# A change to a kernel

A Trainium2 kernel in raw Bass. Each change is traced through the code before it is run; then its result is given, and at the end why.

## The inputs

From the reference program:

~~~python
D_MODEL = 1024
BATCH = 1
SEQ = 512
DEPTH = 2
N_MIXERS = 2
EPS = 1e-6
NEG_INF = -1e30
HG_HEADS = 8
HG_DK = 128
HG_DV = D_MODEL // HG_HEADS
HG_CHUNK = 64
NSA_HEADS = 16
NSA_KV = 4
NSA_GROUP = NSA_HEADS // NSA_KV
NSA_HD = D_MODEL // NSA_HEADS
CMP_LEN = 32
CMP_STRIDE = 16
SEL_LEN = 64
SEL_TOPK = 16
WINDOW = 512
Q_BLOCK = 32
FORCED_SCORE = 1e4
D_FF = 2816
CONV_W = 3
DEPTH_2 = 1
FFN_RES_WEIGHT = 0.5
CONV_DIM = D_MODEL
CONV_K = 3
GLA_HEADS = 4
GLA_DK = D_MODEL // 2 // GLA_HEADS
GLA_DV = D_MODEL // GLA_HEADS
GLA_QK = GLA_HEADS * GLA_DK
GLA_V = GLA_HEADS * GLA_DV
GATE_RANK = 16
GATE_TAU = 16.0
CHUNK = 64
IN_SIZES = (CONV_DIM, CONV_DIM, CONV_DIM, GLA_QK, GLA_QK, GLA_V, GATE_RANK, GLA_V, D_MODEL, D_MODEL)
IN_COLS = sum(IN_SIZES)
SPLIT_POINTS = tuple(int(s) for s in np.cumsum(IN_SIZES)[:-1])
_drawn_inputs = setup_inputs
def setup_inputs(seed=0):
    out = dict(first_inputs(seed))
    for name, value in second_inputs(seed + 1).items():
        if name != "x":
            out[name + "_2"] = value
    return out
def setup_inputs(seed=0):
    import zlib
    import numpy as np
    out = dict(_drawn_inputs(seed))
    spreads = {}
    factors = {'norm_mix': 4.277,
     'norm_ffn': 4.864,
     'hg_gnorm': 8.0,
     'nsa_cmp_pe': 4.323,
     'ffn_conv_b': 7.454,
     'norm_ffn1_g_2': 5.104,
     'norm_mix_g_2': 2.9,
     'gate_b_2': 4.664,
     'gla_norm_g_2': 96.659,
     'norm_ffn2_g_2': 36.008,
     'final_norm_g_2': 20.286}
    for name, (base, spread) in spreads.items():
        noise = np.random.default_rng([zlib.crc32(name.encode()), seed]).standard_normal(out[name].shape)
        drawn = base * np.exp(spread * noise) if base else spread * noise
        out[name] = __import__('jax').numpy.asarray(drawn.astype(out[name].dtype))
    for name, factor in factors.items():
        out[name] = (out[name] * factor).astype(out[name].dtype)
    return out
~~~

## The kernel

This version passes the check below. Parts that the changes do not touch are left out, as marked.

~~~python
import numpy as np
import concourse.bass as bass
from concourse import mybir
from contextlib import ExitStack
ALU = mybir.AluOpType
ACT = mybir.ActivationFunctionType
F32 = mybir.dt.float32
F32R = mybir.dt.float32r
U32 = mybir.dt.uint32
AX = mybir.AxisListType
P = 128
T = 512
D = 1024
KT = D // P
FF = 2816
FT = FF // P
UNIT = 1024
# ... lines 18 to 20 left out
CHUNK = 64
NCHUNK = T // CHUNK
NSA_HEADS, NSA_GROUPS, HD = 16, 4, 64
CMP_LEN, CMP_STRIDE = 32, 16
NCMP = (T - CMP_LEN) // CMP_STRIDE + 1
NC2 = NCMP + NCMP % 2
MASKED = 1e30
KB = 1024
FULL = slice(0, T)
HALVES = (slice(0, T // 2), slice(T // 2, T))
COLS = {}
def _columns():
    at = 0
# ... lines 34 to 41 left out
NCOLS = _columns()
# ... lines 43 to 49 left out
    def up(self, *key):
        self.count += 1
        self.points[key] = self.count
        return self.sem
    def also(self, *key):
        self.points[key] = self.count
# ... lines 56 to 59 left out
class Queue:
    def __init__(self, eng):
        self.eng, self.seen = eng, {}
    def wait_ge(self, sem, value):
        if value > self.seen.get(sem.name, 0):
            self.seen[sem.name] = value
            self.eng.wait_ge(sem, value)
class Dry:
    def __getattr__(self, name):
        return self
    def __call__(self, *args, **kw):
# ... lines 71 to 77 stand in the diff
        return b
class Walk:
    def __init__(self):
        self.u, self.n, self.taken, self.sums = 0, 0, 0, []
class Head:
    pass
def stream_plan():
    ada = [[("a", "ada", (l, g, kp), UNIT) for g in range(12) for kp in range(4)] for l in range(2)]
    def fm(name, tiles):
        return [("w", name, (n,), UNIT) for n in tiles]
    def mix(main, extra):
        out, e = [], 0
        for i, u in enumerate(main):
            out.append(u)
            want = (i + 1) * len(extra) // len(main)
            out += extra[e:want]
            e = want
        return out
# ... lines 96 to 99 left out
    def up(name):
        return fm(name, [t for j in range(FT) for t in (j, FT + j)])
# ... lines 102 to 110 stand in the diff
    plan += up("up1") + down("down1")
    plan += up("bup1") + down("bdown1")
# ... lines 113 to 125 left out
OFF_Q = [0, 128, 384, 768]
NSA_STEPS = [(pair, half, 4 * (2 * (pair // 4) + half) + pair % 4) for pair in range(8) for half in range(2)]
K_CHUNKS = [(k0, min(8, FT - k0)) for k0 in range(0, FT, 8)]
def build(nc, dram):
    plan = stream_plan()
    units = [u for u, entry in enumerate(plan) if entry[0] == "w"]
    n_w = len(units)
    with ExitStack() as ctx:
# ... lines 134 to 136 left out
        def mark(name):
            m = Mark(sem(name))
            marks.append(m)
            return m
        filled = mark("psum_filled")
        weights_hi, weights_lo = mark("weights_hi"), mark("weights_lo")
        ada_added, mod_made = mark("ada_added"), mark("mod_made")
        constants, start_act, start_vec = mark("constants"), mark("start_act"), mark("start_vec")
# ... lines 145 to 159 left out
        h_hi = perm("h_hi", [P, KT, T], F32R)
        h_lo = perm("h_lo", [P, KT, T], F32R)
# ... lines 162 to 168 left out
        mod = perm("mod", [P, 2, 48], F32)
        gain = perm("gain", [P, KT], F32)
        ones = perm("ones", [P, P], F32)
        mean_d = perm("mean_d", [P, P], F32)
        ident = perm("ident", [P, P], F32)
        c_act = perm("c_act", [P, KT], F32)
        eps = cols[:, NCOLS:NCOLS + 1]
        table_probe = cols[:, NCOLS + 1:NCOLS + 2]
        lb = perm("lb", [P, 8], F32)
        one_m_lb = perm("one_m_lb", [P, 8], F32)
        arena = top[0]
        ends = [arena]
        def at(name, offset, shape, dt=F32):
            size = int(np.prod(shape[1:])) * 4
            ends.append(arena + offset + size)
            return nc.alloc_sbuf_tensor_at(name, shape, dt, offset=arena + offset)
        psum = [ctx.enter_context(nc.psum_tensor(f"bank{i}", [P, T], F32))[:, :] for i in range(8)]
        def col(name, i=0, n=1):
            a, _ = COLS[name]
            return cols[:, a + i:a + i + n]
        place, emptied = {}, {}
        def bank(*key):
            return psum[place.get(key, 0)]
# ... lines 192 to 198 left out
                return dram[name][index[0], :, index[1] * P:index[1] * P + n]
            return dram[name][index[0], index[1]]
# ... lines 201 to 208 stand in the diff
                self.act, self.vec, self.pool = mark(f"{tag}_act"), mark(f"{tag}_vec"), mark(f"{tag}_pool")
                o = [base]
                def take(name, shape, dt=F32):
                    size = int(np.prod(shape[1:])) * 4
                    t = at(f"{tag}_{name}", o[0], shape, dt)
                    o[0] += (size + 31) // 32 * 32
                    return t
# ... lines 216 to 225 left out
                self.rstd = take("rstd", [P, T])
                self.mask = take("mask", [P, 4 * CHUNK], U32)
# ... lines 228 to 240 stand in the diff
        first_rstd = at("first_rstd", 94 * KB, [P, T])
        nsa_o = at("nsa_o", 0, [P, 8, T])
# ... lines 243 to 256 left out
        def little(name, shape, dt=F32):
# ... lines 258 to 297 left out
        def stage(name, chunks, scale, norm, weight=None):
# ... lines 299 to 301 left out
        HG_OUT = stage("hg_out", [(0, KT)], lambda n: mod[:, 0, 16 + n:17 + n], 1)
# ... lines 303 to 311 left out
        def tensor_program(e):
# ... lines 313 to 322 stand in the diff
                return psum[b]
# ... lines 324 to 330 stand in the diff
                        m = e.matmul(out[:, i:i + 1], ada_acc[a][:, i * P:(i + 1) * P], ones[:, 0:1], start=True, stop=True)
                    m.then_inc(filled.up("mod", l, g), 1)
# ... lines 333 to 344 left out
            def take(*names):
                q = walk.taken
                follow(q + (len(names) if rest[0] is not None else 4))
                for i, n in enumerate(names):
                    assert plan[units[q + i]][1:3] == n, (plan[units[q + i]], n)
                walk.taken += len(names)
                return list(range(q, q + len(names)))
# ... lines 352 to 361 stand in the diff
                        hi, lo = w_hi[q % SPLIT_SLOTS], w_lo[q % SPLIT_SLOTS]
                        w.wait_ge(*weights_lo(q))
                        w.wait_ge(*ready(k))
# ... lines 365 to 370 left out
            def mean_of_squares(norm, half, which=0):
# ... lines 372 to 377 left out
                w.wait_ge(*norm_act("square", norm, KT - 1, which, half))
                e.matmul(out, mean_d[:, :], square_slots[which][(KT - 1) % 2][:, tokens], start=False,
                         stop=True).then_inc(filled.up("mean", norm, half, which), 1)
            def means(norm, half):
                if NORMS[norm][3]:
                    mean_of_squares(norm, half, 1)
# ... lines 384 to 390 stand in the diff
                    multiply(outs, qs, FULL, src, ready, 0, KT, True, True, names)
                elif rest[0] is not None:
# ... lines 393 to 397 left out
                    multiply(outs, qs, HALVES[1], (h_hi, h_lo), h_made(norm, 1), 0, KT, True, True, names)
                    filled.also("h_read", norm)
# ... lines 400 to 406 stand in the diff
                    q, = take((name, (group, kp)))
                    hi, lo = w_hi[q % SPLIT_SLOTS], w_lo[q % SPLIT_SLOTS]
                    w.wait_ge(*weights_lo(q))
                    for tok in range(4):
# ... lines 411 to 415 left out
                        for j in range(2):
                            k = 2 * kp + j
                            ws = slice(j * T, (j + 1) * T)
                            w.wait_ge(*norm_vec("h", norm, k, 0 if tok < 2 else 1))
# ... lines 420 to 422 left out
                        if kp == 3 or tok == 3:
                            m.then_inc(filled.up(name, group, tok) if kp == 3 else filled.up("part", q), 1)
# ... lines 425 to 436 stand in the diff
                        whole = k0 + nk == end
# ... lines 438 to 440 left out
                outs = [open_bank(G, s.name, n, half) for half in range(2)]
# ... lines 442 to 493 left out
            def output(s, h, d, v, v0):
# ... lines 495 to 499 left out
                for i in range(4):
                    e.matmul(out[:, i * P:(i + 1) * P], v[:, i, v0 + d * P:v0 + (d + 1) * P], sc[:, i, :], start=True, stop=False)
                    for c in range(max(2 * i, 1), 2 * i + 2):
                        cs = slice(c * CHUNK, (c + 1) * CHUNK)
# ... lines 504 to 508 left out
                    mean_of_squares(0, 2)
# ... lines 510 to 534 stand in the diff
            hi, lo = w_hi[q % SPLIT_SLOTS], w_lo[q % SPLIT_SLOTS]
            out = open_bank(G, "nsa_gate", 0)
            w.wait_ge(*weights_lo(q))
            for tok in range(4):
                c = slice(tok * P, (tok + 1) * P)
                for k in range(KT):
                    ws = slice(48 * k, 48 * k + 48)
                    to = out[:, 48 * tok:48 * tok + 48]
# ... lines 543 to 597 left out
                w.wait_ge(*nsa_vec("keys", tile))
# ... lines 599 to 725 left out
        def scalar_program(e):
# ... lines 727 to 739 left out
            def split_to(to):
                while walk.n < min(to, n_w):
                    step()
            def take(n=1):
                split_to(walk.taken + (n if rest[0] is not None else 4))
                walk.taken += n
# ... lines 746 to 841 left out
            def keys_copy(s, h):
                w.wait_ge(*filled(s.tag, "kst", h))
                e.activation(s.kst[:, :, :].rearrange("p a b -> p (a b)"), bank(s.tag, "kst", h),
                             ACT.Copy).then_inc(s.act.up("kst", h), 1)
                emptied[s.tag, "kst", h] = s.act("kst", h)
# ... lines 847 to 859 left out
            def attention_rms(s, h):
                w.wait_ge(*filled(s.tag, "mean", h))
                if h >= 1:
                    w.wait_ge(*s.vec("normed", h - 1))
                e.activation(s.rstd[:, :], bank(s.tag, "mean", h), ACT.Ln, bias=eps[:, 0:1]).then_inc(s.act.up("ln", h), 1)
                emptied[s.tag, "mean", h] = s.act("ln", h)
                w.wait_ge(*s.act("ln", h))
                e.activation(s.rstd[:, :], s.rstd[:, :], ACT.Exp, scale=-0.5).then_inc(s.act.up("rstd", h), 1)
# ... lines 868 to 872 left out
            for k in range(KT):
                if k >= 2:
                    w.wait_ge(*norm_pool("sum", 0, 0, k - 2))
                e.activation(square_slots[0][k % 2], x[:, k, :], ACT.Square).then_inc(norm_act.up("square", 0, k, 0, 2), 1)
# ... lines 877 to 880 left out
            for g in range(2):
                for kp in range(4):
# ... lines 883 to 938 stand in the diff
            for kp in range(4):
# ... lines 940 to 942 left out
            for tok in range(4):
                src = bank("nsa_v", 0, tok).rearrange("p (g d) -> p g d", d=HD)
# ... lines 945 to 959 left out
                        e.activation(k2[rows, par, br, 0, :], src, ACT.Copy).then_inc(nsa_act.up("keys", tile, par, rows.start), 1)
# ... lines 961 to 1163 left out
        def vector_program(e):
# ... lines 1165 to 1167 left out
            def fold(keep=0):
                while len(walk.sums) > keep:
                    l, g = walk.sums.pop(0)
                    w.wait_ge(*filled("mod", l, g))
                    w.wait_ge(cols_landed, 16)
                    e.tensor_tensor(mod[:, l, 4 * g:4 * g + 4], bank("mod", l, g)[:, 0:4], col("ada_b", 48 * l + 4 * g, 4),
                                    ALU.add).then_inc(mod_made.up(l, g), 1)
                    emptied["mod", l, g] = mod_made(l, g)
# ... lines 1176 to 1200 left out
                            e.tensor_scalar(acc, ws, c_act[:, 0:1], None, ALU.mult).then_inc(ada_added.up(l, g, kp, "first"), 1)
# ... lines 1202 to 1213 left out
            def split_to(to):
                while walk.n < min(to, n_w):
                    step()
            def take(n=1):
                split_to(walk.taken + (n if rest[0] is not None else 4))
                walk.taken += n
# ... lines 1220 to 1246 left out
                e.tensor_tensor(r, r1, bank("mean", norm, half, 1)[:, 0:T // 2], ALU.mult).then_inc(norm_vec.up("var1", norm, half), 1)
# ... lines 1248 to 1356 left out
            def mask_scores(s, h):
                sc = s.sc[h % s.n_sc]
                w.wait_ge(*filled(s.tag, "scores", h))
                w.wait_ge(*s.pool("sc_zero"))
                if h >= s.n_sc:
                    w.wait_ge(*filled(s.tag, "o", h - s.n_sc, s.dv // P - 1))
                for i in range(2):
                    half = slice(64 * i, 64 * i + 64)
                    m, src = (a[half, 0:4 * CHUNK].rearrange("p (c t) -> p c t", t=CHUNK) for a in (s.mask, bank(s.tag, "scores", h)))
                    e.copy_predicated(sc[half, :, half], m, src).then_inc(s.vec.up("masked" if i else "masked0", h), 1)
                emptied[s.tag, "scores", h] = s.vec("masked", h)
            def running_sum(s, h, out, logs):
                w.wait_ge(*s.pool("const"))
                e.tensor_tensor_scan(out, s.reset[:, :], logs, 0.0, ALU.mult, ALU.add).then_inc(s.vec.up("sum", h), 1)
# ... lines 1371 to 1384 left out
            def weigh(s, h, q, k):
                nb = s.nb
                kd, qd, qi, dec = s.kd[h % 2], s.qd[h % 2], s.qi[h % 2], s.dec[h % 2]
                ends_ = qi[:, :].rearrange("p (c s) -> p c s", s=CHUNK)[:, :, CHUNK - 1:CHUNK]
                w.wait_ge(*s.act("qi", h))
                if h >= 2:
# ... lines 1391 to 1400 stand in the diff
                w.wait_ge(*s.act("q", h))
                e.tensor_tensor(qd[:, :], qd[:, :], q, ALU.mult).then_inc(s.vec.up("qd", h), 1)
            def state_chain(s, h):
                dv = s.dv
                per = 2 * (T // dv)
                st, dec = s.st, s.dec[h % 2]
# ... lines 1407 to 1423 left out
            def mask_made(s):
                m = s.mask[:, :]
                w.wait_ge(*s.pool("mask"))
                e.tensor_copy(m.rearrange("p (c t) -> p c t", t=CHUNK), s.sc[0][:, :, 0:CHUNK]).then_inc(s.vec.up("mask"), 1)
            w.wait_ge(cols_landed, 16)
            e.tensor_tensor(lb[:, :], col("hg_lb", 0, 8), col("hg_lb", 8, 8), ALU.subtract).then_inc(start_vec.up("lb"), 1)
            w.wait_ge(*start_act("lb"))
            e.tensor_scalar(one_m_lb[:, :], lb[:, :], -1.0, 1.0, ALU.mult, ALU.add).then_inc(start_vec.up("one_m_lb"), 1)
            while walk.u < 17:
# ... lines 1433 to 1487 stand in the diff
                take()
# ... lines 1489 to 1491 left out
            for tok in range(4):
                src = bank("nsa_v", 0, tok).rearrange("p (g d) -> p g d", d=HD)
# ... lines 1494 to 1503 left out
                w.wait_ge(*nsa_act("keys", tile, 1, 64))
# ... lines 1505 to 1508 left out
                                        ALU.subtract).then_inc(nsa_vec.up("keys", tile), 1)
# ... lines 1510 to 1600 left out
                        e.tensor_scalar(dst, dst, sums[late % 2][:, 1, i:i + 1], None, ALU.mult).then_inc(nsa_vec.up("gated", late), 1)
# ... lines 1602 to 1625 left out
                e.tensor_tensor(no_lo[:, i, :], nsa_o[:, i, :], no_hi[:, i, :].bitcast(F32), ALU.subtract).then_inc(nsa_vec.up("split", i), 1)
# ... lines 1627 to 1668 left out
                e.tensor_scalar(t, t, 1.0 / 16.0, None, ALU.mult).then_inc(gla.vec.up("log", h), 1)
# ... lines 1670 to 1680 left out
                    e.tensor_tensor(o, o, gla_r[(2 * h + i) % 4][:, :], ALU.mult).then_inc(gla.vec.up("gated", 2 * h + i), 1)
# ... lines 1682 to 1715 left out
                e.tensor_tensor(g_lo[:, i, :], gla_o[:, i, :], g_hi[:, i, :].bitcast(F32), ALU.subtract).then_inc(gla.vec.up("split", i), 1)
# ... lines 1717 to 1733 left out
        def gpsimd_program(e):
# ... lines 1735 to 1743 left out
                            e.tensor_scalar(ssum, slot, 1.0, None, ALU.mult).then_inc(norm_pool.up("sum", norm, which, 0), 1)
                        else:
                            w.wait_ge(*norm_pool("sum", norm, which, k - 1))
                            e.tensor_tensor(ssum, ssum, slot, ALU.add).then_inc(norm_pool.up("sum", norm, which, k), 1)
# ... lines 1748 to 1764 left out
            def exponents(s, h, b):
# ... lines 1766 to 1771 left out
                e.tensor_tensor(ks[:, :].rearrange("p (c s) -> p c s", s=CHUNK),
                                chunks[:, :, CHUNK - 1:CHUNK].to_broadcast([P, NCHUNK, CHUNK]), chunks,
                                ALU.subtract).then_inc(s.pool.up("ks_diff", h), 1)
                if nb > 1:
                    w.wait_ge(*s.vec("kd_diff", h))
                    e.affine_select(out=kd[:, :, :, :], in_=kd[:, :, :, :], compare_op=ALU.is_ge, fill=-1.0e4, base=bs - 1,
                                    pattern=[[0, NCHUNK], [bs, nb], [-1, CHUNK]],
                                    channel_multiplier=0).then_inc(s.pool.up("kd_masked", h), 1)
# ... lines 1780 to 1786 stand in the diff
                w.wait_ge(*s.vec("dec", h))
                e.tensor_tensor(qi, qi, q, ALU.mult).then_inc(s.pool.up("qi", h), 1)
# ... lines 1789 to 1792 left out
            e.memset(ones[:, :], 1.0).then_inc(constants.up("ones"), 1)
            w.wait_ge(*constants("ones"))
# ... lines 1795 to 1804 stand in the diff
            e.iota(dist[:, :], pattern=[[-1, T]], base=384, channel_multiplier=1,
                   allow_small_or_imprecise_dtypes=True).then_inc(nsa_pool.up("iota"), 1)
            w.wait_ge(*nsa_pool("iota"))
            e.affine_select(out=dist[:, :], in_=dist[:, :], compare_op=ALU.is_ge, fill=MASKED, base=384, pattern=[[-1, T]],
                            channel_multiplier=1).then_inc(nsa_pool.up("dist"), 1)
# ... lines 1810 to 1830 left out
                    e.tensor_scalar(bias_h[n % 2][:, :], dist[:, :], -slope / scale, None, ALU.mult).then_inc(nsa_pool.up("bias", n), 1)
# ... lines 1832 to 1835 left out
                        e.tensor_scalar(dst, dst, sums[late % 2][:, 2, i:i + 1], None, ALU.mult).then_inc(nsa_pool.up("gated", late), 1)
# ... lines 1837 to 1909 left out
    hg, nsa, b_in = a["hg_w_in"][0], a["nsa_w_in"][0], a["w_in_2"][0]
# ... lines 1911 to 1928 left out
    ada = a["ada_w"].reshape(2, 4, 2, P, 12, T).transpose(0, 4, 1, 3, 2, 5)
# ... lines 1930 to 1933 left out
        "hg_q": _tiles(hg[:, 0:D]), "hg_f": _tiles(hg[:, D:2 * D]), "hg_v": _wide(hg[:, 2 * D:3 * D]),
        "hg_g": _tiles(hg[:, 3 * D:4 * D]), "hg_out": _tiles(a["hg_w_out"][0]),
# ... lines 1936 to 1958 left out
~~~

## The check

Each version is built for the chip and then run in the instruction-level simulator with its race detector on. The run must end, and the outputs must be finite and agree with the reference within bounds. A version can fail by a data race, a semaphore race, a deadlock, NaN or inf, wrong values, a read of memory that it has not written, or a refusal by the build. The simulator fills memory that was never written with NaN and refuses most reads of bytes that still belong to an earlier tile.

## Change 1, to the kernel above

~~~diff
--- before.py
+++ after.py
@@ -71,7 +71,7 @@
         return self
 class Ring:
     def __init__(self, banks):
-        self.banks, self.at, self.holder = banks, 0, {}
+        self.banks, self.at = banks, 0
     def next(self):
         b = self.banks[self.at % len(self.banks)]
         self.at += 1
@@ -102,9 +102,9 @@
     heads = [u for h in range(8) for name in ("hg_f", "hg_q", "hg_g") for u in fm(name, [h])]
     values = tm("hg_v", range(2))
     plan = ada[0][:15] + values[:1] + ada[0][15:16] + values[1:4]
-    plan += mix(values[4:] + heads, ada[0][16:]) + fm("hg_out", range(8))
+    plan += mix(values[4:], ada[0][16:22]) + mix(heads, ada[0][22:40]) + fm("hg_out", range(8))
     ffn0 = up("up0") + down("down0")
-    plan += mix(ffn0[:-8], ada[1]) + ffn0[-8:]
+    plan += mix(ffn0[:-8], ada[0][40:] + ada[1]) + ffn0[-8:]
     plan += tm("nsa_v", range(1)) + [("w", "nsa_gate", (0,), 8 * 48)]
     plan += fm("nsa_kv", (0, 1, 2, 3, 4, 6)) + fm("nsa_q", range(4)) + fm("nsa_kv", (5, 7)) + fm("nsa_q", range(4, 8))
     plan += fm("nsa_out", range(8))
@@ -201,8 +201,28 @@
         square_slots = ((hh32[:, 6, :], hh32[:, 7, :]), (hh32[:, 2, :], hh32[:, 3, :]))
         square_sums = (hh32[:, 5, :], hh32[:, 4, :])
         rstd = hl32[:, 7, :]
-        hg_o = at("hg_o", 0, [P, 8, T])
-        hg_v = at("hg_v_tm", 16 * KB, [P, 4, D])
+        hg_act, hg_vec, hg_pool = mark("hg_act"), mark("hg_vec"), mark("hg_pool")
+        HG_SQUARES = (16, 32, 64)
+        hg_at = [0]
+        def hg_take(name, shape, dt=F32):
+            t = at(f"hg_{name}", hg_at[0], shape, dt)
+            hg_at[0] += (int(np.prod(shape[1:])) * 4 + 31) // 32 * 32
+            return t
+        on_hi, on_lo = hg_take("on_hi", [P, 8, T], F32R), hg_take("on_lo", [P, 8, T], F32R)
+        hg_v = hg_take("v_tm", [P, 4, D])
+        hg_e = hg_take("e", [P, 8, T])
+        hg_kq = hg_take("kq", [P, 2, T])
+        hg_b, hg_f = hg_take("b", [P, T]), hg_take("f", [P, T])
+        hg_sq, hg_rstd, hg_ot = hg_take("sq", [P, T]), hg_take("rstd", [P, T]), hg_take("ot", [P, T])
+        hg_g = [hg_take(f"g{i}", [P, T]) for i in range(2)]
+        hg_kst, hg_sc, hg_st = hg_take("kst", [P, 4, P]), hg_take("sc", [P, 4, P]), hg_take("st", [P, 3, P])
+        hg_dec = [hg_take(f"dec{i}", [P, 4]) for i in range(2)]
+        hg_mask, hg_reset = hg_take("mask", [P, T], U32), hg_take("reset", [P, T])
+        hg_mean = hg_take("mean", [P, P])
+        hg_ks, hg_qi = hg_e[:, 5, :], [hg_e[:, 6 + i, :] for i in range(2)]
+        def halves_of(t, first, second, span):
+            n = int(np.prod(t.shape[1:]))
+            return bass.AP(tensor=t, offset=first, ap=[[n, P], [span, T // span], [second - first + span // 2, 2], [1, span // 2]])
         class Gated:
             def __init__(self, tag, base, dv, block):
                 self.tag, self.dv, self.block, self.nb = tag, dv, block, CHUNK // block
@@ -228,13 +248,6 @@
                 self.mean = take("mean", [P, P])
                 self.reset = take("reset", [P, T])
                 self.end = o[0]
-        hg = Gated("hg", 32 * KB, P, 16)
-        hg_b = [at(f"hg_b{i}", hg.end + 2 * KB * i, [P, T]) for i in range(2)]
-        hg_k = [at(f"hg_k{i}", hg.end + 2 * KB * (2 + i), [P, T]) for i in range(2)]
-        hg_q = at("hg_q", hg.end + 8 * KB, [P, T])
-        hg_g = [at(f"hg_g{i}", hg.end + 2 * KB * (5 + i), [P, T]) for i in range(3)]
-        on_hi = at("hg_on_hi", 16 * KB, [P, 8, T], F32R)
-        on_lo = at("hg_on_lo", 32 * KB, [P, 8, T], F32R)
         mid_hi = at("mid_hi", 0, [P, FT, T], F32R)
         mid_lo = at("mid_lo", 44 * KB, [P, FT, T], F32R)
         act_sb = [at(f"act{i}", (88 + 2 * i) * KB, [P, T]) for i in range(3)]
@@ -313,10 +326,11 @@
             w = Queue(e)
             walk = Walk()
             G, S, O = Ring(range(4)), Ring(range(4, 7)), Ring([7])
-            rest = [None]
+            holder = {}
+            rest, mod_ring = [None], [S]
             def open_bank(ring, *key):
                 b = ring.next()
-                before, ring.holder[b] = ring.holder.get(b), key
+                before, holder[b] = holder.get(b), key
                 place[key] = b
                 if before in emptied:
                     w.wait_ge(*emptied[before])
@@ -324,7 +338,7 @@
             def fold(keep=0):
                 while len(walk.sums) > keep:
                     l, g, a = walk.sums.pop(0)
-                    out = open_bank(S, "mod", l, g)
+                    out = open_bank(mod_ring[0], "mod", l, g)
                     w.wait_ge(*ada_added(l, g, 3))
                     w.wait_ge(*constants("ones"))
                     for i in range(4):
@@ -352,10 +366,10 @@
             def follow_ahead(n):
                 for _ in range(2):
                     follow(min(walk.n + 1, walk.taken - n + 4))
-            def multiply(outs, qs, tokens, src, ready, k0, nk, first, last, keys, between=None):
+            def multiply(outs, qs, tokens, src, ready, k0, nk, first, last, keys, between=None, w0=0):
                 for i in range(nk):
                     k = k0 + i
-                    ws = slice(i * P, (i + 1) * P)
+                    ws = slice((w0 + i) * P, (w0 + i + 1) * P)
                     if between is not None and i == between[0]:
                         between[1]()
                     for out, q, key in zip(outs, qs, keys):
@@ -384,7 +398,7 @@
                 mean_of_squares(norm, half, 0)
             def h_made(norm, half):
                 return lambda k: norm_vec("h", norm, k, half)
-            def products(norm, names, src=None, ready=None):
+            def products(norm, names, src=None, ready=None, folds=True):
                 qs = take(*((n, (i,)) for n, i in names))
                 outs = [open_bank(G, n, i) for n, i in names]
                 if src is not None:
@@ -400,7 +414,8 @@
                 else:
                     multiply(outs, qs, FULL, (h_hi, h_lo), h_made(norm, 1), 0, KT, True, True, names)
                     filled.also("h_read", norm)
-                fold()
+                if folds:
+                    fold()
             def token_products(norm, name, group):
                 outs = [open_bank(G, name, group, tok) for tok in range(4)]
                 for kp in range(4):
@@ -425,12 +440,12 @@
                     filled.also("unit", q)
                     filled.also("h_read", norm)
                     fold()
-            def add_to_x(s, src, ready):
+            def add_to_x(s, src, ready, begin=0):
                 n_chunks = len(s.chunks)
                 end = s.chunks[-1][0] + s.chunks[-1][1]
                 def unit(n, *chunks):
                     return take(*((s.name, (n, k0) if n_chunks > 1 else (n,)) for k0, nk in chunks))
-                for n in range(KT - 1):
+                for n in range(begin, KT - 1):
                     out = open_bank(G, s.name, n)
                     for k0, nk in s.chunks:
                         q, = unit(n, (k0, nk))
@@ -510,25 +525,91 @@
             fold()
             for g in range(2):
                 token_products(0, "hg_v", g)
-            for h in range(10):
-                if 1 <= h < 9:
-                    scores(hg, h - 1)
-                if h < 8:
-                    products(0, [("hg_f", h)])
+            HG, HS = Ring(range(3)), S
+            mod_ring[0] = Ring([3])
+            def hg_product(name, h, folds=False):
+                q, = take((name, (h,)))
+                out = open_bank(HG, name, h)
+                multiply([out], [q], FULL, (h_hi, h_lo), h_made(0, 1), 0, KT, True, True, [(name, h)])
+                filled.also("h_read", 0)
+                if folds:
+                    fold()
+            def hg_scores(h):
+                out = open_bank(HS, "hg_scores", h)
+                w.wait_ge(*hg_vec("weighed", h))
+                for c in range(4):
+                    cs = slice(c * P, (c + 1) * P)
+                    e.matmul(out[:, cs], hg_e[:, 0, cs], hg_e[:, 1, cs], start=True, stop=True)
+                for c in range(4):
+                    for i, half in reversed(list(enumerate(HG_SQUARES))):
+                        for a in range(0, P, 2 * half):
+                            keys = slice(c * P + a, c * P + a + half)
+                            queries = slice(c * P + a + half, c * P + a + 2 * half)
+                            m = e.matmul(out[a:a + half, queries], hg_e[:, 2 + i, keys], hg_e[:, 2 + i, queries], start=True, stop=True)
+                m.then_inc(filled.up("hg_scores", h), 1)
+                out = open_bank(HS, "hg_kst", h)
+                w.wait_ge(*constants("ident"))
+                for c in range(4):
+                    cs = slice(c * P, (c + 1) * P)
+                    m = e.transpose(out[:, cs], hg_ks[:, cs], ident[:, :])
+                m.then_inc(filled.up("hg_kst", h), 1)
+            def hg_states(h):
+                out = open_bank(HS, "hg_states", h)
+                w.wait_ge(*hg_act("kst", h))
+                w.wait_ge(*hg_act("v", 1, 3))
+                for c in range(3):
+                    m = e.matmul(out[:, c * P:(c + 1) * P], hg_kst[:, c, :], hg_v[:, c, h * P:(h + 1) * P], start=True, stop=True)
+                m.then_inc(filled.up("hg_states", h), 1)
+            def hg_output(h):
+                out = open_bank(O, "hg_o", h)
+                w.wait_ge(*hg_vec("masked", h))
+                w.wait_ge(*hg_vec("states", h))
+                for c in range(4):
+                    cs = slice(c * P, (c + 1) * P)
+                    m = e.matmul(out[:, cs], hg_v[:, c, h * P:(h + 1) * P], hg_sc[:, c, :], start=True, stop=c == 0)
+                    if c > 0:
+                        m = e.matmul(out[:, cs], hg_st[:, c - 1, :], hg_qi[h % 2][:, cs], start=False, stop=True)
+                m.then_inc(filled.up("hg_o", h), 1)
+            def hg_mean_of_squares(h):
+                out = open_bank(HS, "hg_mean", h)
+                w.wait_ge(*hg_act("square", h))
+                w.wait_ge(*hg_pool("const"))
+                e.matmul(out, hg_mean[:, :], hg_sq[:, :], start=True, stop=True).then_inc(filled.up("hg_mean", h), 1)
+            for h in range(8):
+                hg_product("hg_f", h, folds=True)
                 if h >= 2:
-                    out = open_bank(S, "hg", "mean", h - 2)
-                    w.wait_ge(*hg.act("square", h - 2))
-                    w.wait_ge(*hg.pool("const"))
-                    e.matmul(out, hg.mean[:, :], hg.sq[0][:, :], start=True, stop=True).then_inc(filled.up("hg", "mean", h - 2), 1)
-                if 1 <= h < 9:
-                    states(hg, h - 1, hg_v, (h - 1) * P, hg.act("v", 1, 3))
-                if h < 8:
-                    products(0, [("hg_q", h)])
-                if 1 <= h < 9:
-                    output(hg, h - 1, 0, hg_v, (h - 1) * P)
-                if h < 8:
-                    products(0, [("hg_g", h)])
-            add_to_x(HG_OUT, (on_hi, on_lo), lambda k: hg.vec("split", k))
+                    hg_mean_of_squares(h - 2)
+                if h >= 1:
+                    hg_scores(h - 1)
+                hg_product("hg_q", h)
+                if h >= 1:
+                    hg_states(h - 1)
+                hg_product("hg_g", h)
+                if h >= 1:
+                    hg_output(h - 1)
+            qs = take(*(("hg_out", (n,)) for n in range(4)))
+            outs = [open_bank(G, "hg_out", n) for n in range(3)]
+            def out_part(n, k0, nk):
+                last = k0 + nk == KT
+                multiply([outs[n]], [qs[n]], FULL, (on_hi, on_lo), lambda k: hg_vec("split", k), k0, nk, k0 == 0, last,
+                         [("hg_out", n) if last else ("part", qs[n], k0)], w0=k0)
+            out_part(0, 0, 6)
+            fold()
+            mod_ring[0] = S
+            hg_mean_of_squares(6)
+            hg_scores(7)
+            out_part(1, 0, 6)
+            hg_states(7)
+            out_part(2, 0, 6)
+            hg_output(7)
+            outs.append(open_bank(G, "hg_out", 3))
+            out_part(3, 0, 6)
+            hg_mean_of_squares(7)
+            for n in range(4):
+                out_part(n, 6, 1)
+            for n in range(4):
+                out_part(n, 7, 1)
+            add_to_x(HG_OUT, (on_hi, on_lo), lambda k: hg_vec("split", k), begin=4)
             ffn(0)
             token_products(2, "nsa_v", 0)
             q, = take(("nsa_gate", (0,)))
@@ -883,56 +964,82 @@
                     take()
                 for tok in range(4):
                     w.wait_ge(*filled("hg_v", g, tok))
-                    e.activation(hg_v[:, tok, g * T:(g + 1) * T], bank("hg_v", g, tok), ACT.Copy).then_inc(hg.act.up("v", g, tok), 1)
-                    emptied["hg_v", g, tok] = hg.act("v", g, tok)
+                    e.activation(hg_v[:, tok, g * T:(g + 1) * T], bank("hg_v", g, tok), ACT.Copy).then_inc(hg_act.up("v", g, tok), 1)
+                    emptied["hg_v", g, tok] = hg_act("v", g, tok)
             for h in range(10):
-                late = h - 1
-                if 0 <= late < 8:
-                    keys_copy(hg, late)
+                late, older = h - 1, h - 2
                 if h < 8:
                     take()
-                    k = hg_k[h % 2][:, :]
-                    s = hg.sq[1][:, :]
+                elif h == 8:
+                    split_to(walk.taken + 4)
+                if 0 <= late < 8:
+                    w.wait_ge(*filled("hg_g", late))
+                    if late >= 2:
+                        w.wait_ge(*hg_vec("split", late - 2))
+                    e.activation(hg_g[late % 2][:, :], bank("hg_g", late), ACT.Sigmoid).then_inc(hg_act.up("g", late), 1)
+                if h < 8:
+                    f = hg_f[:, :]
                     w.wait_ge(*filled("hg_f", h))
                     if h >= 1:
-                        w.wait_ge(*hg.vec("sum", h - 1))
-                    e.activation(s, bank("hg_f", h), ACT.Sigmoid).then_inc(hg.act.up("f", h), 1)
+                        w.wait_ge(*hg_vec("sum", h - 1))
+                    e.activation(f, bank("hg_f", h), ACT.Sigmoid).then_inc(hg_act.up("f", h), 1)
+                    if h >= 1:
+                        w.wait_ge(*hg_vec("weighed", h - 1))
+                    e.activation(hg_kq[:, 0, :], bank("hg_f", h), ACT.Sigmoid, scale=-1.0).then_inc(hg_act.up("k", h), 1)
+                    emptied["hg_f", h] = hg_act("k", h)
+                    w.wait_ge(*hg_act("f", h))
+                    w.wait_ge(*start_vec("one_m_lb"))
+                    e.activation(f, f, ACT.Ln, scale=one_m_lb[:, h:h + 1], bias=lb[:, h:h + 1]).then_inc(hg_act.up("log", h), 1)
+                if older >= 0:
+                    r = hg_rstd[:, :]
+                    w.wait_ge(*filled("hg_mean", older))
+                    if older >= 1:
+                        w.wait_ge(*hg_vec("normed", older - 1))
+                    e.activation(r, bank("hg_mean", older), ACT.Ln, bias=eps[:, 0:1]).then_inc(hg_act.up("ln", older), 1)
+                    emptied["hg_mean", older] = hg_act("ln", older)
+                    w.wait_ge(*hg_act("ln", older))
+                    e.activation(r, r, ACT.Exp, scale=-0.5).then_inc(hg_act.up("rstd", older), 1)
+                if 0 <= late < 8:
+                    w.wait_ge(*filled("hg_kst", late))
+                    if late >= 1:
+                        w.wait_ge(*filled("hg_states", late - 1))
+                    e.activation(hg_kst[:, :, :].rearrange("p a b -> p (a b)"), bank("hg_kst", late),
+                                 ACT.Copy).then_inc(hg_act.up("kst", late), 1)
+                    emptied["hg_kst", late] = hg_act("kst", late)
+                if h < 8:
+                    b = hg_b[:, :]
+                    take()
+                    w.wait_ge(*hg_vec("sum", h))
+                    if h >= 1:
+                        w.wait_ge(*filled("hg_kst", h - 1))
+                    for c in range(4):
+                        cs, end = slice(c * P, (c + 1) * P), (c + 1) * P
+                        e.activation(hg_ks[:, cs], b[:, cs], ACT.Exp, scale=-1.0, bias=b[:, end - 1:end]).then_inc(hg_act.up("ks", h), 1)
                     if h >= 2:
-                        w.wait_ge(*hg.vec("kd", h - 2))
-                        w.wait_ge(*hg.pool("ks", h - 2))
-                    e.activation(k, bank("hg_f", h), ACT.Sigmoid, scale=-1.0).then_inc(hg.act.up("k", h), 1)
-                    emptied["hg_f", h] = hg.act("k", h)
-                if 0 <= late < 8:
-                    w.wait_ge(*filled("hg_g", late))
-                    if late >= 3:
-                        w.wait_ge(*hg.vec("gated", late - 3))
-                    e.activation(hg_g[late % 3][:, :], bank("hg_g", late), ACT.Sigmoid).then_inc(hg.act.up("g", late), 1)
-                if h < 8:
-                    w.wait_ge(*hg.act("f", h))
-                    w.wait_ge(*start_vec("one_m_lb"))
-                    e.activation(s, s, ACT.Ln, scale=one_m_lb[:, h:h + 1], bias=lb[:, h:h + 1]).then_inc(hg.act.up("log", h), 1)
-                if h >= 2:
-                    attention_rms(hg, h - 2)
+                        w.wait_ge(*filled("hg_o", h - 2))
+                    e.activation(hg_dec[h % 2][:, :].unsqueeze(2), b.rearrange("p (c s) -> p c s", s=P)[:, :, P - 1:P],
+                                 ACT.Exp).then_inc(hg_act.up("dec", h), 1)
+                    e.activation(hg_qi[h % 2], b, ACT.Exp).then_inc(hg_act.up("qi", h), 1)
+                    diagonal, squares = (hg_e[:, i:j, :].rearrange("p a s -> p (a s)") for i, j in ((0, 2), (2, 5)))
+                    w.wait_ge(*hg_vec("diagonal", h))
+                    e.activation(diagonal, diagonal, ACT.Exp).then_inc(hg_act.up("diagonal", h), 1)
+                    w.wait_ge(*filled("hg_q", h))
+                    if h >= 1:
+                        w.wait_ge(*hg_vec("weighed", h - 1))
+                    e.activation(hg_kq[:, 1, :], bank("hg_q", h), ACT.Identity, scale=one_m_lb[:, h:h + 1]).then_inc(hg_act.up("q", h), 1)
+                    emptied["hg_q", h] = hg_act("q", h)
+                    w.wait_ge(*hg_vec("squares", h))
+                    e.activation(squares, squares, ACT.Exp).then_inc(hg_act.up("squares", h), 1)
+                if older >= 0:
+                    w.wait_ge(*hg_vec("gated", older))
+                    e.activation(on_hi[:, older, :], hg_g[older % 2][:, :], ACT.Copy).then_inc(hg_act.up("split", older), 1)
                 if h < 8:
                     take()
-                    w.wait_ge(*filled("hg_q", h))
-                    if h >= 1:
-                        w.wait_ge(*hg.vec("qd", h - 1))
-                        w.wait_ge(*hg.pool("qi", h - 1))
-                    e.activation(hg_q[:, :], bank("hg_q", h), ACT.Copy).then_inc(hg.act.up("q", h), 1)
-                    emptied["hg_q", h] = hg.act("q", h)
-                    exponentials(hg, h, hg_b[h % 2][:, :])
                 if 0 <= late < 8:
-                    w.wait_ge(*filled("hg", "o", late, 0))
+                    w.wait_ge(*filled("hg_o", late))
                     if late >= 1:
-                        w.wait_ge(*filled("hg", "mean", late - 1))
-                    e.activation(hg.sq[0][:, :], bank("hg", "o", late, 0), ACT.Square).then_inc(hg.act.up("square", late), 1)
-                if h < 8:
-                    take()
-            w.wait_ge(*filled("hg", "o", 7, 0))
-            for h in range(8):
-                w.wait_ge(*hg.vec("gated", h))
-                e.activation(on_hi[:, h, :], hg_o[:, h, :], ACT.Copy).then_inc(hg.act.up("split", h), 1)
+                        w.wait_ge(*filled("hg_mean", late - 1))
+                    e.activation(hg_sq[:, :], bank("hg_o", late), ACT.Square).then_inc(hg_act.up("square", late), 1)
             load_table(ACT.Ln)
             add_to_x(HG_OUT)
             ffn(0)
@@ -1391,10 +1498,7 @@
                     w.wait_ge(*s.vec("states", h - 2))
                 e.tensor_copy(dec[:, :].unsqueeze(2), ends_).then_inc(s.vec.up("dec", h), 1)
                 w.wait_ge(*s.act("kd", h))
-                if s is hg:
-                    w.wait_ge(*s.vec("k", h))
-                else:
-                    w.wait_ge(*s.act("k", h))
+                w.wait_ge(*s.act("k", h))
                 k4 = k.rearrange("p (c s) -> p c s", s=CHUNK).unsqueeze(2).to_broadcast([P, NCHUNK, nb, CHUNK])
                 e.tensor_tensor(kd[:, :, :, :], kd[:, :, :, :], k4, ALU.mult).then_inc(s.vec.up("kd", h), 1)
                 w.wait_ge(*s.act("qd", h))
@@ -1433,55 +1537,102 @@
                 step()
             fold()
             norm_tiles(0, range(KT), 2, norm_gain(0), during=(1, 3, 5))
-            mask_made(hg)
+            w.wait_ge(*hg_pool("mask"))
+            e.tensor_copy(hg_mask[:, :], hg_sc[:, :, :].rearrange("p c t -> p (c t)")).then_inc(hg_vec.up("mask"), 1)
             for g in range(2):
                 for kp in range(4):
                     take()
                     fold()
             for h in range(10):
                 late, older = h - 1, h - 2
-                if 0 <= late < 8:
-                    mask_scores(hg, late)
                 if h < 8:
                     take()
-                    fold()
+                elif h == 8:
+                    split_to(walk.taken + 4)
                 if 0 <= late < 8:
-                    g = hg_g[late % 3][:, :]
-                    w.wait_ge(*hg.act("g", late))
-                    e.tensor_tensor(g, g, bank("hg_g", late), ALU.mult).then_inc(hg.vec.up("g", late), 1)
-                    emptied["hg_g", late] = hg.vec("g", late)
+                    g = hg_g[late % 2][:, :]
+                    w.wait_ge(*hg_act("g", late))
+                    e.tensor_tensor(g, g, bank("hg_g", late), ALU.mult).then_inc(hg_vec.up("g", late), 1)
+                    emptied["hg_g", late] = hg_vec("g", late)
                 if h < 8:
-                    k, b = hg_k[h % 2][:, :], hg_b[h % 2][:, :]
-                    w.wait_ge(*hg.act("k", h))
-                    e.tensor_scalar(k, k, one_m_lb[:, h:h + 1], None, ALU.mult).then_inc(hg.vec.up("k", h), 1)
-                    w.wait_ge(*hg.act("log", h))
-                    if h >= 2:
-                        w.wait_ge(*hg.act("qi", h - 2))
-                        w.wait_ge(*hg.pool("ks_diff", h - 2))
-                    running_sum(hg, h, b, hg.sq[1][:, :])
-                    exponents(hg, h, b)
+                    w.wait_ge(*hg_act("log", h))
+                    w.wait_ge(*hg_pool("const"))
+                    if h >= 1:
+                        w.wait_ge(*hg_act("qi", h - 1))
+                        w.wait_ge(*hg_vec("squares", h - 1))
+                    e.tensor_tensor_scan(hg_b[:, :], hg_reset[:, :], hg_f[:, :], 0.0, ALU.mult, ALU.add).then_inc(hg_vec.up("sum", h), 1)
+                if 0 <= late < 8:
+                    w.wait_ge(*filled("hg_scores", late))
+                    w.wait_ge(*hg_pool("sc_zero"))
+                    if late >= 1:
+                        w.wait_ge(*filled("hg_o", late - 1))
+                    e.copy_predicated(hg_sc[:, :, :].rearrange("p c t -> p (c t)"), hg_mask[:, :],
+                                      bank("hg_scores", late)).then_inc(hg_vec.up("masked", late), 1)
+                    emptied["hg_scores", late] = hg_vec("masked", late)
+                fold()
+                if h < 8:
+                    if h >= 1:
+                        w.wait_ge(*filled("hg_kst", h - 1))
+                    w.wait_ge(*hg_vec("sum", h))
+                    blocks = hg_b[:, :].rearrange("p (n s) -> p n s", s=16)
+                    middle = blocks[:, :, 7:8].to_broadcast([P, T // 16, 16])
+                    k_to, q_to = (hg_e[:, i, :].rearrange("p (n s) -> p n s", s=16) for i in range(2))
+                    e.tensor_tensor(k_to, middle, blocks, ALU.subtract).then_inc(hg_vec.up("diagonal_k", h), 1)
+                    e.tensor_tensor(q_to, blocks, middle, ALU.subtract).then_inc(hg_vec.up("diagonal", h), 1)
+                    for i, half in enumerate(HG_SQUARES):
+                        spans = hg_b[:, :].rearrange("p (n s) -> p n s", s=2 * half)
+                        to = hg_e[:, 2 + i, :].rearrange("p (n s) -> p n s", s=2 * half)
+                        last = spans[:, :, half - 1:half].to_broadcast([P, T // (2 * half), half])
+                        e.tensor_tensor(to[:, :, 0:half], last, spans[:, :, 0:half], ALU.subtract).then_inc(hg_vec.up("keys", h, i), 1)
+                        e.tensor_tensor(to[:, :, half:], spans[:, :, half:], last, ALU.subtract).then_inc(hg_vec.up("squares", h), 1)
                 if older >= 0:
-                    o = hg_o[:, older, :]
-                    w.wait_ge(*hg.act("rstd", older))
-                    w.wait_ge(*hg.act("square", older))
-                    e.scalar_tensor_tensor(out=o, in0=bank("hg", "o", older, 0), scalar=col("gnorm"), in1=hg.rstd[:, :], op0=ALU.mult,
-                                           op1=ALU.mult).then_inc(hg.vec.up("normed", older), 1)
-                    emptied["hg", "o", older, 0] = hg.vec("normed", older)
-                    w.wait_ge(*hg.vec("normed", older))
-                    e.tensor_tensor(o, o, hg_g[older % 3][:, :], ALU.mult).then_inc(hg.vec.up("gated", older), 1)
-                if 0 <= late < 8:
-                    state_chain(hg, late)
+                    o, g = hg_ot[:, :], hg_g[older % 2][:, :]
+                    w.wait_ge(*hg_act("rstd", older))
+                    w.wait_ge(*hg_act("square", older))
+                    if older >= 1:
+                        w.wait_ge(*hg_vec("gated", older - 1))
+                    e.scalar_tensor_tensor(out=o, in0=bank("hg_o", older), scalar=col("gnorm"), in1=hg_rstd[:, :], op0=ALU.mult,
+                                           op1=ALU.mult).then_inc(hg_vec.up("normed", older), 1)
+                    emptied["hg_o", older] = hg_vec("normed", older)
+                    w.wait_ge(*hg_vec("normed", older))
+                    w.wait_ge(*hg_vec("g", older))
+                    e.tensor_tensor(g, g, o, ALU.mult).then_inc(hg_vec.up("gated", older), 1)
                 if h < 8:
                     take()
-                    fold()
-                    weigh(hg, h, hg_q[:, :], hg_k[h % 2][:, :])
+                if 0 <= late < 8:
+                    dec, src = hg_dec[late % 2], bank("hg_states", late)
+                    w.wait_ge(*filled("hg_states", late))
+                    if late >= 1:
+                        w.wait_ge(*filled("hg_o", late - 1))
+                    w.wait_ge(*hg_act("dec", late))
+                    e.tensor_copy(hg_st[:, 0, :], src[:, 0:P]).then_inc(hg_vec.up("state", late, 0), 1)
+                    w.wait_ge(*hg_vec("state", late, 0))
+                    e.scalar_tensor_tensor(out=hg_st[:, 1, :], in0=hg_st[:, 0, :], scalar=dec[:, 1:2], in1=src[:, P:2 * P], op0=ALU.mult,
+                                           op1=ALU.add).then_inc(hg_vec.up("state", late, 1), 1)
+                    w.wait_ge(*hg_vec("state", late, 1))
+                    e.scalar_tensor_tensor(out=hg_st[:, 2, :], in0=hg_st[:, 1, :], scalar=dec[:, 2:3], in1=src[:, 2 * P:3 * P], op0=ALU.mult,
+                                           op1=ALU.add).then_inc(hg_vec.up("states", late), 1)
+                    emptied["hg_states", late] = hg_vec("states", late)
+                if h < 8:
+                    kq = hg_kq[:, :, :]
+                    w.wait_ge(*hg_act("diagonal", h))
+                    w.wait_ge(*hg_act("k", h))
+                    w.wait_ge(*hg_act("q", h))
+                    e.tensor_tensor(hg_e[:, 0:2, :], hg_e[:, 0:2, :], kq, ALU.mult).then_inc(hg_vec.up("weigh_diagonal", h), 1)
+                    w.wait_ge(*hg_act("ks", h))
+                    w.wait_ge(*hg_act("qi", h))
+                    inter = hg_e[:, 5:8, :][:, 0:2 + h % 2:1 + h % 2, :]
+                    e.tensor_tensor(inter, inter, kq, ALU.mult).then_inc(hg_vec.up("weigh_inter", h), 1)
+                    w.wait_ge(*hg_act("squares", h))
+                    for i, half in enumerate(HG_SQUARES):
+                        to = halves_of(hg_e, (2 + i) * T, (2 + i) * T, 2 * half)
+                        e.tensor_tensor(to, to, halves_of(hg_kq, 0, T, 2 * half), ALU.mult).then_inc(hg_vec.up("weighed", h), 1)
+                if older >= 0:
+                    w.wait_ge(*hg_act("split", older))
+                    e.tensor_tensor(on_lo[:, older, :], hg_g[older % 2][:, :], on_hi[:, older, :].bitcast(F32),
+                                    ALU.subtract).then_inc(hg_vec.up("split", older), 1)
+                if h < 8:
                     take()
-                    fold()
-            w.wait_ge(*filled("hg", "o", 7, 0))
-            for h in range(8):
-                w.wait_ge(*hg.act("split", h))
-                w.wait_ge(*hg.vec("gated", h))
-                e.tensor_tensor(on_lo[:, h, :], hg_o[:, h, :], on_hi[:, h, :].bitcast(F32), ALU.subtract).then_inc(hg.vec.up("split", h), 1)
             add_to_x(HG_OUT)
             ffn(0)
             for kp in range(4):
@@ -1780,7 +1931,7 @@
             def weigh(s, h, q, k):
                 ks, qi = s.ks[h % 2][:, :], s.qi[h % 2][:, :]
                 w.wait_ge(*s.act("ks", h))
-                w.wait_ge(*(s.vec("k", h) if s is hg else s.act("k", h)))
+                w.wait_ge(*s.act("k", h))
                 e.tensor_tensor(ks, ks, k, ALU.mult).then_inc(s.pool.up("ks", h), 1)
                 w.wait_ge(*s.act("qi", h))
                 w.wait_ge(*s.act("q", h))
@@ -1795,10 +1946,17 @@
             e.affine_select(out=ident[:, :], in_=ident[:, :], compare_op=ALU.not_equal, fill=1.0, base=0, pattern=[[-1, P]],
                             channel_multiplier=1).then_inc(constants.up("ident"), 1)
             square_sums_of(0)
-            gated_constants(hg)
-            for h in range(8):
-                exponents(hg, h, hg_b[h % 2][:, :])
-                weigh(hg, h, hg_q[:, :], hg_k[h % 2][:, :])
+            e.memset(hg_mean[:, :], 1.0 / P)
+            e.memset(hg_sc[:, :, :], 1.0).then_inc(hg_pool.up("ones"), 1)
+            w.wait_ge(*hg_pool("ones"))
+            e.affine_select(out=hg_sc[:, :, :], in_=hg_sc[:, :, :], compare_op=ALU.is_ge, fill=0.0, base=0, pattern=[[0, 4], [1, P]],
+                            channel_multiplier=-1).then_inc(hg_pool.up("mask"), 1)
+            e.memset(hg_reset[:, :], 1.0).then_inc(hg_pool.up("reset"), 1)
+            r = hg_reset[:, :].rearrange("p (c s) -> p c s", s=P)
+            w.wait_ge(*hg_pool("reset"))
+            e.memset(r[:, :, 0:1], 0.0).then_inc(hg_pool.up("const"), 1)
+            w.wait_ge(*hg_vec("mask"))
+            e.memset(hg_sc[:, :, :], 0.0).then_inc(hg_pool.up("sc_zero"), 1)
             square_sums_of(1)
             square_sums_of(2)
             w.wait_ge(*filled("down0", KT - 1, 1))
~~~

### Trace

1. The diff, in order.
   - `Ring` loses `holder`; one `holder` dict is now shared by all rings.
   - Plan: `ada[0][16:22]` goes with the values, `[22:40]` with the heads, `[40:]` into ffn0.
   - New HG buffers from arena offset 0, marks `hg_act`, `hg_vec`, `hg_pool`, and `halves_of`. The old `hg` Gated object goes.
   - `mod_ring`, `w0` in `multiply`, `folds`, `begin` in `add_to_x`.
   - Tensor: HG ring on banks 0-2, mod on bank 3, S on 4-6, O on 7; 128-token chunks; hg_out in parts.
   - Scalar and vector head loops rewritten, the pool one removed; the `s is hg` branches are removed.

2. Space. on_hi, on_lo, v and e take 16 KiB each, making 64. kq 4 gives 68; b and f 72; sq, rstd, ot 78; two g 82; kst and sc 86; st 87.5. Two dec take 64 B, mask and reset 4 KiB, mean 0.5, ending near 92.1 KiB. `first_rstd` at 94 KiB is clear. `mid_hi` at 0 now covers on_hi and on_lo. Its writers follow up0 matmuls, which follow the hg_out matmuls on the PE. The Trainium skill says MATMULs complete in program order.

3. Scores. Does every query/key pair with q >= k get a value? The diagonal product writes all 128x128, relative to element 7 of each 16-block. Squares 64 (a=0), 32 (a=0,64) and 16 (a=0,32,64,96) overwrite rows a..a+half, columns a+half..a+2*half. These are exactly the pairs in different 16-blocks. Output partitions start at 0/32/64/96, which are legal column tiles by the Trainium skill. All use `start=True`, so clearing bits loses no data, and no later matmul accumulates there. The lower triangle (q < p) is dropped by `copy_predicated`; the mask keeps q - p >= 0.

4. Values. Square exponents are last - b for keys and b - last for queries, both <= 0. Diagonal exponents span at most 8 steps. `one_m_lb` moved from k to q (`ACT.Identity, scale=one_m_lb`); both score and inter terms contain exactly one k and one q, so the product is unchanged. States: st0=S0, st1=dec1*st0+S1, st2=dec2*st1+S2; chunk c uses st[c-1] with qi=exp(b)q, and ks=exp(b_end-b)k. Correct.

5. Access patterns. `halves_of(hg_e, (2+i)*T, (2+i)*T, 2*half)` has middle step half. For `hg_kq` the step is T+half, so first halves get k and second halves q at matching columns. n is 4096 and 1024. The `inter` slice: even h gives planes 5,6; odd h `0:3:2` gives 5,7. These match ks and `hg_qi[h%2]`.

6. Buffer reuse, head h.
   - `hg_f` is written after `sum` h-1, and kq after `weighed` h-1, the last of the three increments.
   - b is scanned after act `qi` h-1 (ks and dec are earlier on that FIFO queue) and vec `squares` h-1.
   - e planes 0-4 wait `filled("hg_kst", h-1)`, issued after the scores matmuls; ks waits the same.
   - qi and dec wait `filled("hg_o", h-2)`, itself behind `states` h-2.
   - sc and st wait hg_o late-1. kst waits states late-1. sq waits mean late-1. rstd waits normed older-1.
   - g waits `split` late-2. ot waits `gated` older-1.
   None is left open.

7. S ring, four opens on three banks: Sc0, K0, St0, M0, Sc1, K1, St1, M1. M0 replaces Sc0 (masked 0), Sc1 replaces K0 (kst 0), K1 replaces St0 (states 0), St1 replaces M0 (ln 0). At tensor trip h, M(h-2) needs act `square` h-2 and vec `masked` h-2, both in trip h-1 of those queues. K(h-1) needs `states` h-2, also trip h-1. St(h-1) needs `ln` h-2, which act issues in trip h before `kst` h-1. No cycle.

8. Bank 3 for mod: can it deadlock? The vector `fold()` now follows `masked`, which waits for scores(h-1), issued after the tensor fold. Two sums in one fold would hang: the tensor would wait for `mod_made` of the first. Ada units walked at fold h are floor(0.75*(3h+3)): 2, 4, 6, 9, 11, 13, 15, and 18 at h=7. Groups end at 2, 6, 10, 14, 18: folds 0, 2, 4, 6, 7, one each. Fold 7 needs `mod_made` of group 8, made in vector trip 6. The arithmetic closes it.

9. HG ring: f, q, g always fall on banks 0, 1, 2. Bank 2 at h waits vec `g` h-1, early in vector trip h. The first holders are the hg_v banks, emptied by act `v`; the shared `holder` carries this across rings. PSUM sharing: hg_g is read by act then vec with a wait; hg_o is read by act Square, and vec waits `square`. No bank conflict.

10. Weight slots. Tensor takes four hg_out units together, 24..27 counted from the heads. Vector and scalar run `split_to(walk.taken + 4)` at h == 8, reaching 28. If there are four slots, unit 27 needs unit 23 (hg_g 7) read, which comes before the parts. `SPLIT_SLOTS` is left out. Unit 28 waits until `add_to_x`.

11. Tail. `out_part(0,0,6)` needs split 0..5, done in vector trip 7. Then mean 6, scores 7, kst 7, states 7 and output 7 need masked 7, states 7 and normed 6 of vector trip 8. Mean 7 needs square 7, which needs gated 6. Split 6 is vector trip 8. Split 7 is trip 9 after mean 7, which is issued before `out_part(n,7,1)`. Weight slices use `w0=k0`, so tiles 6 and 7 are taken correctly. Banks 0-3 hold four separate groups; hg_out 3 waits for the last mod on bank 3. The flags inside `multiply` are left out.

12. Mod timing. HG_OUT needs columns 16..23 (groups 4,5), folded by trip 0. The next norm needs groups 6..9, folded by trip 7. Groups 10,11 are the second gate, arriving within about nine ffn0 units, before down0. The exact waits are left out.

13. Pool. memset 1, select, vec `mask`, then zero; `masked` waits `sc_zero`. Scan waits `const`, after reset column 0 of each 128 is zeroed. `hg_mean` is memset earlier on the same queue; each core finishes it before its share of `const`, whose completion needs all cores.

14. Weighing. The riskiest new access is the mod product on the single bank 3, closed by the one-group-per-fold count of step 8, with `w.wait_ge(*emptied[before])` guarding the bank. Next is the in-place weighing of `hg_e`, closed by waits on `diagonal`, `squares`, `ks` and `qi`. Residual risk is in unseen `add_to_x`, slot counts and builder rules for strided slices. The forecast is a pass.

Verdict before the run: it passes the check (chance of passing: 74 in 100).

### Result

The version passed the check. It also gave the right result on a Trainium2 chip.

## Why change 1 passed

A near version deadlocked:

~~~text
DeadlockException: Deadlock detected!
simulate(): machine quiescent with 19 timeline(s) still parked — deadlock:
  core 0 I-14345: parked on SemWait { wait: SyncWait { sync_type: semaphore, id: 100, ant_name: Some("psum_filled"), wait_mode: sem_ge_imm, wait_value: Some(51), wait_reg: None }, receive_overhead_ns: 8 }
  core 0 I-17674: parked on SemWait { wait: SyncWait { sync_type: semaphore, id: 100, ant_name: Some("psum_filled"), wait_mode: sem_ge_imm, wait_value: Some(52), wait_reg: None }, receive_overhead_ns: 7 }
[cut]
~~~

From that version to this one:

~~~diff
--- before.py
+++ after.py
@@ -328,5 +328,5 @@
             G, S, O = Ring(range(4)), Ring(range(4, 7)), Ring([7])
             holder = {}
-            rest = [None]
+            rest, mod_ring = [None], [S]
             def open_bank(ring, *key):
                 b = ring.next()
@@ -339,5 +339,5 @@
                 while len(walk.sums) > keep:
                     l, g, a = walk.sums.pop(0)
-                    out = open_bank(S, "mod", l, g)
+                    out = open_bank(mod_ring[0], "mod", l, g)
                     w.wait_ge(*ada_added(l, g, 3))
                     w.wait_ge(*constants("ones"))
@@ -526,5 +526,6 @@
             for g in range(2):
                 token_products(0, "hg_v", g)
-            HG, HS = Ring(range(3)), Ring(range(3, 7))
+            HG, HS = Ring(range(3)), S
+            mod_ring[0] = Ring([3])
             def hg_product(name, h, folds=False):
                 q, = take((name, (h,)))
@@ -595,4 +596,5 @@
             out_part(0, 0, 6)
             fold()
+            mod_ring[0] = S
             hg_mean_of_squares(6)
             hg_scores(7)
@@ -1568,5 +1570,5 @@
                                       bank("hg_scores", late)).then_inc(hg_vec.up("masked", late), 1)
                     emptied["hg_scores", late] = hg_vec("masked", late)
-                    fold()
+                fold()
                 if h < 8:
                     if h >= 1:
~~~

The place that could most easily break is the modulation bank. In each head trip the tensor queue runs `fold()` before `hg_mean_of_squares(h - 2)` and `hg_scores(h - 1)`. From trip 1 on, the vector queue folds only after `w.wait_ge(*filled("hg_scores", late))`. So nothing opened between the tensor fold and those scores may need the bank that the fold just took. The rule comes from the code: `open_bank` waits for `emptied[before]`.

`mod_ring[0] = Ring([3])` keeps this. Bank 3 then holds only modulation groups during the head loop. Groups 5 to 9 fold in trips 0, 2, 4, 6 and 7, at most one a trip. Group 5 follows an `hg_v` product on that bank, emptied by the scalar copy, and each later group finds its predecessor made in an earlier vector trip.

In the near version mod used `S` (banks 4 to 6) while `HS` rotated separately over banks 3 to 6. `hg_mean` always fell on bank 6. Taking 20 fills before the heads and a ninth `S` opening for group 7 (both partly on left-out lines), group 7 takes bank 6 in trip 4. Mean 2 then waits for `mod_made(0, 7)`, the vector fold waits for scores 3, and scores 3 follow mean 2 on the tensor queue. The same count makes mean 2 fill 51 and scores 3 fill 52, the two `psum_filled` values in the message. The pairing of I-14345 and I-17674 with these waits is likely, not named.

The trace in hindsight. The forecast was right. Step 8 decided it: it saw that the vector `fold()` waits for scores issued after the tensor fold, and counted one group per fold. Its ada counts 2, 4, 6, 9, 11, 13, 15, 18 recount correctly, and step 7 closes the other half, the three-bank `S` order. Step 10 rested on the left-out `SPLIT_SLOTS`, step 11 on unseen flags in `multiply`, step 12 on left-out waits. The pass settles these for the simulator, and the chip run gave the right result. The trace named no second fault.

To carry over. When two rings of PSUM banks overlap and one engine frees a bank only after a later product of the other, list the openings between the two and check that none lands on that bank, in a middle trip as well as the first. A shared holder table adds the wait but does not prevent the cycle.
